# A change to a kernel

A Trainium2 kernel in raw Bass. Each change is traced through the code before it is run; then its result is given, and at the end why.

## The inputs

From the reference program:

~~~python
D_MODEL = 1024
BATCH = 1
SEQ = 256
DEPTH = 2
CHUNK = 64
Q_BLOCK = 128
N_A_LAYERS = DEPTH // 2
N_B_LAYERS = DEPTH - N_A_LAYERS
CONV_WIDTH = 31
D_FF = 4 * D_MODEL
N_HEADS = 8
QK_NOPE_DIM = 128
QK_ROPE_DIM = 64
QK_HEAD_DIM = QK_NOPE_DIM + QK_ROPE_DIM
V_HEAD_DIM = 128
Q_LORA_RANK = 384
KV_LORA_RANK = 256
ROPE_BASE = 10000.0
RMS_EPS = 1e-6
LN_EPS = 1e-5
HEAD_DIM = 64
ROPE_DIM = HEAD_DIM // 4
ROPE_THETA = 500000.0
N_FOX_HEADS = 8
N_DSA_HEADS = 8
N_MOBA_HEADS = D_MODEL // HEAD_DIM
DSA_KV_RANK = 128
DSA_NOPE_DIM = HEAD_DIM - ROPE_DIM
DSA_V_DIM = HEAD_DIM
N_IDX_HEADS = 4
IDX_DIM = 64
DSA_TOPK_MAX = 256
MOBA_BLOCK = 256
MOBA_TOPB_MAX = 3
D_FF_2 = 2816
CONV_WIDTH_2 = 3
MOBA_Q_CHUNK = 16
EPS = 1e-6
N_EVEN = (DEPTH + 1) // 2
N_ODD = DEPTH // 2
FOX_WIDTH = N_FOX_HEADS * HEAD_DIM
DSA_WIDTH = N_DSA_HEADS * HEAD_DIM
EVEN_IN_DIM = sum(EVEN_SIZES)
ODD_IN_DIM = 3 * N_MOBA_HEADS * HEAD_DIM
_drawn_inputs = setup_inputs
def setup_inputs(seed=0):
    out = dict(first_inputs(seed))
    for name, value in second_inputs(seed + 1).items():
        if name != "x":
            out[name + "_2"] = value
    return out
def setup_inputs(seed=0):
    import zlib
    import numpy as np
    out = dict(_drawn_inputs(seed))
    spreads = {}
    factors = {'conv_b_pw1': 2.865,
     'conv_ln_b': 2.749,
     'mla_q_norm_g': 3.315,
     'attn_norm_2': 8.0,
     'ffn_norm_2': 8.0,
     'final_norm_2': 2.91,
     'b_fox_f_2': 5.232,
     'g_ckv_2': 8.0,
     'w_uk_2': 2.951,
     'conv_b_2': 8.0}
    for name, (base, spread) in spreads.items():
        noise = np.random.default_rng([zlib.crc32(name.encode()), seed]).standard_normal(out[name].shape)
        drawn = base * np.exp(spread * noise) if base else spread * noise
        out[name] = __import__('jax').numpy.asarray(drawn.astype(out[name].dtype))
    for name, factor in factors.items():
        out[name] = (out[name] * factor).astype(out[name].dtype)
    return out
~~~

## The kernel

This version passes the check below. Parts that the changes do not touch are left out, as marked.

~~~python
from contextlib import ExitStack
import numpy as np
import concourse.bass as bass
from concourse import mybir
P = 128
D = 1024
T = 256
DC = D // P
TT = T // P
D_FF = 4096
FC = D_FF // P
D_FF2 = 2816
# ... lines 13 to 24 left out
NOPE, ROPE = 128, 64
Q_RANK, KV_RANK = 384, 256
MOBA_HEADS = 16
HD = 64
ROPE2 = 16
IDX_HEADS = 4
TOPK = T // 4
CHUNK = 64
UNIT = 4096
HALF = UNIT // 2
SW = 256.0
SX = 4.0
SF = 1.0
INV = 1.0 / (SW * SX)
INVF = 1.0 / (SW * SF)
# ... lines 40 to 46 left out
EVEN_ITEMS = 21
# ... lines 48 to 50 left out
E_TURN = {n + 2: p for n, p in E_SCORES.items()}
E_OUT = {12: 0, 14: 1, 18: 2, 19: 3, 21: 4, 23: 5, 25: 6, 27: 7}
E_UP = {20: 3, 22: 4, 24: 5, 26: 6}
# ... lines 54 to 64 stand in the diff
SCORES_SLOT = {5: 0, 7: 1, 9: 2, 11: 3, 15: 4, 17: 5, 21: 6, 23: 7}
TURN_SLOT = {n + 2: c for n, c in SCORES_SLOT.items()}
OUT_SLOT = {n + 3: c for n, c in SCORES_SLOT.items()}
# ... lines 68 to 70 left out
def rope_item(n):
    group, r, _ = odd_item(n)
    return 4 * group + r if 0 <= n < ODD_ITEMS and r < 4 else None
ROPE_SLOT = {2: [0], 3: [1, 2], 4: [3]}
for _n in range(6, ODD_ITEMS):
# ... lines 76 to 83 left out
STREAM = [("pw1", 4), ("pw2", 2), ("ff1_0", 8), ("ff2_0", 8), ("kv", 1), ("dq", 1), ("ukv", 1), ("uq", 2),
          ("wo", 2), ("ff1_1", 8), ("ff2_1", 8), ("even", 6), ("oute", 2), ("up_0", 11), ("down_0", 8),
          ("odd", 6), ("outo", 2), ("up_1", 11), ("down_1", 8)]
FIRST = {}
UNITS = 0
for _name, _n in STREAM:
    FIRST[_name] = UNITS
    UNITS += _n
HALVES = 2 * UNITS
# ... lines 93 to 96 left out
SPREAD = {"mla": (1, 2 * FIRST["uq"] + 5, 2)}
def spread(kind, step, last):
    first, g, halves = SPREAD[kind]
# ... lines 100 to 107 left out
VCOL = {}
# ... lines 109 to 115 left out
CCOL = {}
# ... lines 117 to 125 left out
NORM_CHUNKS = dict(NORMS)
# ... lines 127 to 129 left out
    at, found = 0, {}
# ... lines 131 to 195 left out
def conformer_mla_fox_dsa_moba_kernel(nc, w_stream, vec_dram, const_dram, x_dram, pos_dram, out_dram):
    with ExitStack() as ctx:
# ... lines 198 to 201 left out
        staged = sb("staged", [P, 2, UNIT])
# ... lines 203 to 210 left out
        x_hi = sb("x_hi", [P, DC, T], F16)
        x_lo = sb("x_lo", [P, DC, T], F16)
        f_hi = sb("f_hi", [P, FC, T], F16)
# ... lines 214 to 234 left out
        logf_rows = sb("logf_rows", [P, TT, 2, 64])
# ... lines 236 to 241 left out
        LATE_SCALE = stat[:, 2, :]
        g_in = (f_hi[:, FC - DC:FC], f_lo[:, FC - DC:FC])
# ... lines 244 to 246 left out
        pack_hi, pack_lo = pack_weights(f_hi), pack_weights(f_lo)
# ... lines 248 to 250 left out
            "p (r h t) -> p r h t", r=PACK, h=2) for b in (qT, kT) for i in range(2)]
        u_rows = nc.dram_tensor("u_rows", (DC, P, U_ROW), F16, kind="Internal").ap()
        idx16 = idx[:].rearrange("p b n -> p (b n)").bitcast(F16)
# ... lines 254 to 259 stand in the diff
        def v(name, i=0, n=1):
            return vec[:, VCOL[name] + i:VCOL[name] + i + n]
        def k(name, n=None):
# ... lines 263 to 269 left out
        landed = [sem("landed_0"), sem("landed_1")]
        hi_split = sem("hi_split")
        lo_split = sem("lo_split")
# ... lines 273 to 292 left out
        late_ready = sem("late_ready")
# ... lines 294 to 302 left out
        product = {n: sem(f"{n}_product") for n, _ in STREAM}
        drained = {n: sem(f"{n}_drained") for n, _ in STREAM if n not in h_ready}
        u_product = [sem(f"u_{i}_product") for i in range(2)]
# ... lines 306 to 334 left out
        fox_logf = sem("fox_logf")
# ... lines 336 to 364 left out
        KINDS = {
            "mla": dict(heads=HEADS, latent=HEADS, terms=mla_terms, mask=lambda hd: k("mla_mask"), pair=False,
                        scale=float(NOPE + ROPE) ** -0.5, v=lambda hd, t: val[:, t, P * hd:P * hd + P]),
# ... lines 368 to 402 left out
        def _(sp):
            sp.dma_start(h[:], x_dram).then_inc(x_loaded, 16)
            early = CCOL["mla_mask"]
# ... lines 406 to 442 left out
            def early_unit(u):
                sp.wait_ge(lo_split, 2 * u - 2)
                sp.dma_start(staged[:, u % 2, :], w_stream[u]).then_inc(landed[u % 2], 16)
# ... lines 446 to 454 left out
            early_unit(6)
            early_unit(7)
# ... lines 457 to 464 left out
                sp.dma_start(out_dram[:, c, :], xn[:, c, :]).then_inc(stored, 16)
            sp.wait_ge(stored, 16 * DC)
        @block.tensor
# ... lines 468 to 478 stand in the diff
                return last
            def part(name, s, first, end, kc, xh, xl, c):
                for j in range(first, end):
                    out = ps[:, j, 0:T]
                    wh, wl = weights(s, (j * kc + c) * P, P)
                    pe.matmul(out, wh, xh[:, c, :], start=(c == 0), stop=False)
                    pe.matmul(out, wh, xl[:, c, :], start=False, stop=False)
                    last = pe.matmul(out, wl, xh[:, c, :], start=False, stop=(c == kc - 1))
                    if c == kc - 1:
                        last.then_inc(product[name], 1)
            def together(name, n, xh, xl, fresh):
                arrived(2 * FIRST[name] + (n - 1) // 2)
                for c in range(DC):
                    fresh(c)
                    part(name, FIRST[name] % 2, 0, n, DC, xh, xl, c)
            def rows(out, s, o, n, kc, xh, xl, t, fresh=None):
                for c in range(kc):
                    if fresh:
                        fresh(c)
                    wh, wl = weights(s, o + n * c, n)
# ... lines 499 to 509 left out
            def normed(name):
                def fresh(c):
                    pe.wait_ge(x_lo_ready, SPLIT_AT[name] + c + 1)
                return fresh
# ... lines 514 to 562 left out
            def begun(name):
                def fresh(c):
# ... lines 565 to 568 left out
            def hidden(ready, n):
                def fresh(c):
# ... lines 571 to 747 left out
            for half in range(2):
                for t in range(TT):
                    b = bank("ukv", n)
                    for c in range(2):
                        o = HALF + D * c + 512 * half
                        wh, wl = weights(u % 2, o, 512)
                        xh, xl = (y[:, 8 + c, P * t:P * t + P] for y in (f_hi, f_lo))
# ... lines 755 to 840 left out
            def even_out(p):
# ... lines 842 to 852 left out
                pe.wait_ge(drained["even"], 12 if c < 2 else 18)
# ... lines 854 to 859 left out
            def even_up(p):
                i = p - DSA_FIRST
                pe.wait_ge(o_lat, i + 1)
                for e in range(2):
                    pe.matmul(ps[64 * e:64 * e + 64, 7, 0:T], v("w_uv2", HD * (2 * i + e), HD), lats[:, e, :], start=True,
                              stop=True).then_inc(o_up, 1)
            def latent_queries(i):
                pe.wait_ge(turned, ROPE_AT["even"] + 5 + i)
                pe.wait_ge(heads["probsT"], 2 * i + 4)
                for e in range(2):
                    r = slice(64 * e, 64 * e + 64)
# ... lines 871 to 880 stand in the diff
                        if c == (5 if n == 3 else (1, 6)[e]):
                            pe.wait_ge(drained["even"], max(E_SWAP_ITEM[i] + 1, 3))
                            swap("even", i)
                    if n == 5 and c == 2:
                        pe.wait_ge(drained["even"], 4)
                        for t in range(TT):
                            last = pe.transpose(ps[:, 3, 32 * t:32 * t + 32], gate_rows[:, P * t:P * t + P],
                                                cst[32:64, CCOL["ident"] + 32:CCOL["ident"] + 64])
                        last.then_inc(gates_turned, 1)
                    if n in (5, 6) and c == 5:
# ... lines 891 to 907 stand in the diff
                            last = pe.matmul(ps[:, 3, 0:T], logf_rows[:, t, :, :].rearrange("p e h -> p (e h)"),
                                             k("upto")[:, T * t:T * t + T], start=(t == 0), stop=(t == TT - 1))
                        last.then_inc(fox_cum, 1)
                    if n in E_OUT and c == out_at:
                        if E_OUT[n] == 0:
                            pe.wait_ge(ckv_rows, 1)
                        even_out(E_OUT[n])
                    if n in E_LATENT and c == latent_at:
# ... lines 916 to 921 stand in the diff
                        even_turn(E_TURN[n])
                return fresh
            together("even", 3, x_hi, x_lo, begun("attn_0"))
            add_square("attn_0", DC - 1)
            for n in range(3, EVEN_ITEMS):
                if n % 2 == 0:
                    arrived(2 * u0 + n // 2)
                pe.wait_ge(drained["even"], n - 2 if n < 5 else n - 1)
                u, at = u0 + n // 4, HALF * (n // 2 % 2)
                out = ps[:, even_bank(n), 0:T]
                if even_place(n):
                    last = features(out, u % 2, at + D * (n % 2), DC, x_hi, x_lo, even_slot(n))
                else:
                    last = rows(out, u % 2, at, T, DC, x_hi, x_lo, n % 2, even_slot(n))
                last.then_inc(product["even"], 1)
            u0 = FIRST["oute"]
            def mixed(j, b, chunks, fresh=None):
                s, o = (u0 + j // 4) % 2, j % 4 * D
                for i, c in enumerate(chunks):
# ... lines 941 to 943 left out
                    wh, wl = weights(s, o + P * c, P)
                    xh, xl = (y[:, c, :] for y in o_in)
# ... lines 946 to 949 left out
            for j, chunks in enumerate(E_FIRST_PART):
                if j % 2 == 0:
                    arrived(2 * u0 + j // 2)
                if j < 2:
                    pe.wait_ge(drained["even"], EVEN_ITEMS - j)
                else:
                    pe.wait_ge(part_added, j - 1)
                mixed(j, (j + 1) % 2, chunks, even_slot(EVEN_ITEMS + j)).then_inc(part_product, 1)
            for j in range(DC):
# ... lines 959 to 961 left out
                mixed(j, bank("oute", j), rest).then_inc(product["oute"], 1)
            def glu_mlp(layer):
                up, down = f"up_{layer}", f"down_{layer}"
                u0, units = FIRST[up], dict(STREAM)[up]
                def unit(i, s):
                    for j in range(2):
                        pe.wait_ge(lo_split, i * 4 + (2 * (u0 + s) + j + 1))
                        n = 2 * s + j
# ... lines 970 to 981 stand in the diff
                with pe.Fori(1, units // 2) as i:
                    unit(i, 0)
                    unit(i, 1)
                unit(units // 2, 0)
                pe.wait_ge(drained[up], GC)
                pe.sem_inc(drained[down], 2)
                u0 = FIRST[down]
                with pe.Fori(0, dict(STREAM)[down] // 2) as i:
                    for s in range(2):
                        pe.wait_ge(lo_split, i * 4 + (2 * (u0 + s) + 2))
                        pe.wait_ge(drained[down], i * 2 + (s + 1))
                        features(ps[:, s, 0:T], (u0 + s) % 2, 0, GC, f_hi, f_lo,
                                 None if s else hidden(p_lo_ready[layer], GC)).then_inc(product[down], 1)
# ... lines 995 to 1027 left out
            def moba_slot(n):
                def fresh(c):
# ... lines 1030 to 1047 left out
            for n in range(ODD_ITEMS):
# ... lines 1049 to 1058 left out
                last.then_inc(product["odd"], 1)
            u0 = FIRST["outo"]
            for j in range(3):
                if j != 1:
                    arrived(2 * u0 + j // 2)
                if j < 2:
                    pe.wait_ge(drained["odd"], ODD_ITEMS - 1 + j)
                fresh = moba_slot(ODD_ITEMS + j)
                for c in range(DC - 2):
                    fresh(c)
                    part("outo", u0 % 2, j, j + 1, DC, *o_in, c)
            for c in range(DC - 2, DC):
                pe.wait_ge(heads["o_lo"], z + c + 1)
                part("outo", u0 % 2, 0, 3, DC, *o_in, c)
            linear("outo", 4, *o_in, done=3)
# ... lines 1074 to 1077 left out
        def _(act):
            def hi(g, s, at, n=HALF):
                o = HALF * (g % 2)
                if g:
                    act.wait_ge(landed[s], at)
                act.activation(w_hi[:, s, o:o + n], staged[:, s, o:o + n], ACT.Copy, scale=SW).then_inc(hi_split, 1)
# ... lines 1084 to 1090 stand in the diff
                act.wait_ge(landed[g // 2 % 2], 16 * (g // 4 + 1))
                ins = act.activation(w_hi[:, g // 2 % 2, o:o + QUARTER], staged[:, g // 2 % 2, o:o + QUARTER], ACT.Copy,
                                     scale=SW)
                if q == 3:
                    ins.then_inc(hi_split, 1)
# ... lines 1096 to 1099 left out
            def root(name):
                late = name in LATE
                act.wait_ge(summed, NORM_AT[name] + 1)
                if name in BY_TOKEN:
                    o, b = COLUMN.get(name, 0), SUM_BANK.get(name, 6)
                    dst, src = root_col[:, o:o + TT], ps[:, b:b + TT, 0]
                else:
                    dst, src = stat[:, 0, :], STAT
                act.activation(dst, src, ACT.Sqrt, bias=k("input_eps" if late else "rms_eps"),
                               scale=(INV ** -2 if late else 1.0) / (P * NORM_CHUNKS[name])).then_inc(rooted, 1)
            def square_last(name, norm, bank, scale, bias=0.0):
                act.wait_ge(product[name], DC)
                act.wait_ge(m_added, ADDED_AT[norm] + DC - 2)
                act.activation(sq[:, 1, :], ps[:, bank, 0:T], ACT.Square, scale=scale, bias=bias).then_inc(last_squared, 1)
            def begin(name, dst, ready, i, c, ahead=0):
                act.wait_ge(ready, i * 2 + (c + 1 + ahead))
                at = bass.ds(i * 2 + c, 1)
                act.activation(dst[:, at, :], h[:, at, :], ACT.Copy,
                               scale=vec[:, bass.ds(i * 2 + (VCOL["kv_in" if name == "mix_pre_1" else name] + c), 1)]
                               ).then_inc(x_hi_ready, 1)
                act.activation(sq[:, at, :], h[:, at, :], ACT.Square).then_inc(squared, 1)
            def exp_next():
                act.activation(unused[:], k("rms_eps"), ACT.Exp)
            def root_next():
                act.activation(unused[:], k("rms_eps"), ACT.Sqrt)
            def his(name, dst, first=0, end=None):
                base = SCALE_AT[name]
                for c in range(first, end or NORM_CHUNKS[name]):
                    act.wait_ge(scaled, base + c + 1)
                    act.activation(dst[:, c, :], xn[:, c, :], ACT.Copy, scale=SX).then_inc(x_hi_ready, 1)
            def evac(name, n, dst, scale=INV, cols=T):
                act.wait_ge(product[name], n + 1)
                act.activation(dst, ps[:, n % RING, 0:cols], ACT.Copy, scale=scale).then_inc(drained[name], 1)
            def behind(name, norm=None):
# ... lines 1134 to 1140 stand in the diff
                act.wait_ge(product[name], DC)
                split(2 * FIRST[name] + 7)
            def attention(kind, start=0, stop=None):
                spec, s, z = KINDS[kind], A[kind], EARLIER[kind]
                H, latent = spec["heads"], spec["latent"]
                for i in range(start, stop or length(kind)):
                    if i < H:
# ... lines 1148 to 1151 left out
                        for t in range(TT):
                            sl = slice(P * t, P * t + P * (t + 1))
                            last = act.activation(probs[:, i % 3, sl], scores[:, b, sl], ACT.Exp, bias=peak[:, b, 2 + t:3 + t],
# ... lines 1155 to 1157 left out
                    if 0 <= hd < H:
# ... lines 1159 to 1161 left out
                        act.activation(probsT[:, hd % 2, :], ps[:, (6, 2)[hd % 2], 0:SPAN], ACT.Copy).then_inc(
                            s["probsT"], 1)
                    for c, b, hd in ended(kind, i):
                        act.wait_ge(s["out"], z + hd + 1)
                        act.activation(x_hi[:, c, :], ps[:, b, 0:T], ACT.Copy, scale=SX).then_inc(s["o_hi"], 1)
# ... lines 1167 to 1183 left out
            for j in range(DC):
# ... lines 1185 to 1187 left out
                act.activation(m[:, 2 * (j % 2), :], ps[:, 2 * j % RING, 0:T], ACT.Sigmoid, bias=v("b_pw1", DC + j),
                               scale=INV).then_inc(drained["pw1"], 1)
# ... lines 1190 to 1192 left out
                act.activation(glu_parts[:, j % U_RING, 0, TAPS - 1:TAPS - 1 + T], m[:, 2 * (j % 2) + 1, :], ACT.Copy,
                               scale=INV * SX).then_inc(u_hi_ready, 1)
# ... lines 1195 to 1332 left out
            def weighted(i):
# ... lines 1334 to 1336 left out
                act.activation(scores[:, i % 2, :], ps[:, 4 + i % 2, 0:SPAN], ACT.Relu,
                               scale=float(HD) ** -0.5 * float(IDX_HEADS) ** -0.5).then_inc(dots_relu, 1)
            def even_exp(p):
                for e in range(2):
# ... lines 1341 to 1344 left out
                    for t in range(TT):
                        sl = slice(P * t, P * t + P * (t + 1))
# ... lines 1347 to 1349 left out
            def even_turned(p):
                for e in range(2):
# ... lines 1352 to 1354 left out
                    act.activation(probsT[:, e, :], ps[:, (6, 3)[e], 0:SPAN], ACT.Copy).then_inc(heads["probsT"], 1)
            def even_latent(i):
                for e in range(2):
                    act.wait_ge(q_lat, 2 * i + e + 1)
                    act.activation(qlatT[:, 2 * i + e, :], ps[:, (6, 3)[e], 0:T], ACT.Copy).then_inc(q_lat_ready, 1)
            def even_high(p):
# ... lines 1361 to 1364 left out
                act.activation(o_in[0][:, EVEN_PAIRS[p], :], ps[:, 7, 0:T], ACT.Copy, scale=SX).then_inc(heads["o_hi"], 1)
            even_evac(0)
            root("attn_0")
# ... lines 1368 to 1370 left out
            for n in range(4, EVEN_ITEMS + len(E_FIRST_PART)):
                if n <= EVEN_ITEMS:
                    even_evac(n - 1)
                if n == 5:
                    act.wait_ge(gates_turned, 1)
                    for t in range(TT):
                        last = act.activation(gates[:, t, :], ps[:, 3, 32 * t:32 * t + 12], ACT.Copy,
                                              scale=root_col[:, TT + t:TT + t + 1])
                    last.then_inc(gates_ready, 1)
                if n == 6:
# ... lines 1381 to 1398 stand in the diff
                    even_latent(E_LATENT[n])
                if n in E_OUT and dsa_pair(E_OUT[n]):
                    act.wait_ge(heads["out"], 2 * E_OUT[n] + 2)
                    act.activation(lats.rearrange("p e t -> p (e t)"), ps[:, 7, :], ACT.Copy).then_inc(o_lat, 1)
                if n in E_UP:
                    even_high(E_UP[n])
                if n in E_OUT and not dsa_pair(E_OUT[n]):
                    even_high(E_OUT[n])
                for half in E_SPLIT.get(n, ()):
# ... lines 1408 to 1412 left out
            def glu_mlp(layer, last_stage):
                up, down = f"up_{layer}", f"down_{layer}"
                act.wait_ge(product[("oute", "outo")[layer]], DC)
# ... lines 1416 to 1419 left out
                def pair(i, n, parts=(True, True)):
# ... lines 1421 to 1426 left out
                    if new:
                        act.wait_ge(drained[up], i * 4 + (n + 1))
                        wait_from(act, u_drained[layer], i * 4 + (n - 1))
                        act.activation(tmp[:, j, :], pad[:, j, 0:T], ACT.Identity,
                                       bias=vec[:, bass.ds(i * 4 + (VCOL[f"b_cv_{layer}"] + n), 1)],
                                       scale=vec[:, bass.ds(i * 4 + (VCOL[f"taps2_{layer}"] + n), 1)]).then_inc(
                            g_first[layer], 1)
                    if old:
                        act.wait_ge(u_drained[layer], i * 4 + n)
                        act.activation(f_hi[:, bass.ds(i * 4 + (n - 1), 1), :], tmp[:, 3 - j:4 - j, :], ACT.Copy,
                                       scale=SF).then_inc(p_hi_ready[layer], 1)
# ... lines 1438 to 1468 left out
            def odd_evac(n):
# ... lines 1470 to 1477 left out
                act.activation(val[:, r - 4, T * group:T * group + T], ps[:, n % 2, 0:T], ACT.Copy,
                               scale=root_col[:, TT + r - 4:TT + r - 3]).then_inc(drained["odd"], 1)
            def moba_exp(c):
                for hd in (2 * c, 2 * c + 1):
# ... lines 1482 to 1485 left out
                    for t in range(TT):
                        sl = slice(P * t, P * t + P * (t + 1))
# ... lines 1488 to 1490 left out
            def moba_turned(c):
                for hd in (2 * c, 2 * c + 1):
# ... lines 1493 to 1495 left out
                    act.activation(probsT[:, hd % 2, :], ps[:, (6, 3)[hd % 2], 0:SPAN], ACT.Copy).then_inc(heads["probsT"], 1)
            def moba_high(c):
                act.wait_ge(heads["out"], z + 2 * c + 2)
                act.activation(o_in[0][:, c, :], ps[:, 7, 0:T], ACT.Copy, scale=SX).then_inc(heads["o_hi"], 1)
            for n in range(1, ODD_ITEMS + 3):
                if n <= ODD_ITEMS:
                    odd_evac(n - 1)
                if n == 1:
                    root("attn_1")
                    exp_next()
# ... lines 1506 to 1508 left out
                    moba_exp(SCORES_SLOT[n - 1])
                if n in OUT_SLOT:
# ... lines 1511 to 1519 stand in the diff
            root("final")
        @block.gpsimd
        def _(pool):
# ... lines 1523 to 1530 left out
            def scale_gates(layer):
                pool.wait_ge(inverted, NORM_AT[f"ffn2_{layer}"] + 1)
                with pool.Fori(0, GC // 2) as i:
                    for j in range(2):
                        pool.wait_ge(g_silu[layer], i * 2 + (j + 1))
                        pool.tensor_tensor(tmp[:, j, :], tmp[:, j, :], LATE_SCALE, ALU.mult).then_inc(g_normed[layer], 1)
            def divide(kind, first, end):
                s, z = A[kind], EARLIER[kind]
                for hd in range(first, end):
                    pool.wait_ge(s["inv"], z + hd + 1)
                    for t in range(TT):
                        sl = slice(P * t, P * t + P * (t + 1))
                        last = pool.tensor_tensor(probs[:, hd % 3, sl], probs[:, hd % 3, sl],
                                                  peak[:, hd % 2, 6 + t:7 + t].to_broadcast([P, P * (t + 1)]), ALU.mult)
                    last.then_inc(s["norm"], 1)
# ... lines 1546 to 1580 left out
        def _(dve):
# ... lines 1582 to 1588 left out
            def lo(s, e, at, n=HALF):
                o = HALF * e
                dve.wait_ge(hi_split, at)
# ... lines 1592 to 1598 stand in the diff
                if name in BY_TOKEN:
                    o = COLUMN.get(name, 0)
                    dve.reciprocal(root_col[:, o + TT:o + 2 * TT], root_col[:, o:o + TT]).then_inc(inverted, 1)
                    return
                dve.reciprocal(LATE_SCALE if name in LATE else stat[:, 1, :], stat[:, 0, :]).then_inc(inverted, 1)
            def low(name, c, dst):
                dve.wait_ge(x_hi_ready, SPLIT_AT[name] + c + 1)
                dve.scalar_tensor_tensor(dst[1][:, c, :], h[:, c, :], v("kv_in" if name == "mix_pre_1" else name, c),
                                         dst[0][:, c, :], ALU.mult, ALU.subtract).then_inc(x_lo_ready, 1)
            def query_low(c):
                dve.wait_ge(q_in_hi, c + 1)
                dve.scalar_tensor_tensor(x_lo[:, c, :], h[:, c, :], v("mix_pre_1", c), x_hi[:, c, :], ALU.mult,
                                         ALU.subtract).then_inc(q_in_lo, 1)
            def x_lows(name, c, dst):
                dve.wait_ge(x_hi_ready, SPLIT_AT[name] + c + 1)
                dve.scalar_tensor_tensor(dst[1][:, c, :], xn[:, c, :], SX, dst[0][:, c, :], ALU.mult,
                                         ALU.subtract).then_inc(x_lo_ready, 1)
# ... lines 1616 to 1621 left out
            def scale(name, src, gain, dst, lag=1, meanwhile=None):
# ... lines 1623 to 1644 left out
            def evac(name, n, dst, scale=INV):
                dve.wait_ge(product[name], n + 1)
                dve.tensor_scalar(dst, ps[:, n % RING, 0:T], scale, None, ALU.mult).then_inc(drained[name], 1)
# ... lines 1648 to 1656 left out
            def into_m(name, norm):
                u0 = FIRST[name]
                chain(dve.memset(stat[:, 3, :], 0.0))
                for n in range(DC):
                    if n == DC - 1:
                        dve.wait_ge(last_squared, POSTS.index(norm) + 1)
                    if name == "pw2":
                        dve.wait_ge(product[name], n + 1)
# ... lines 1665 to 1668 left out
                    if n < DC - 1:
                        dve.wait_ge(drained[name], n + 1)
                        add_square(m[:, n:n + 1, :], n % 2, ADDED_AT[norm] + n)
                    if n % 2 and n < DC // 2:
# ... lines 1673 to 1687 stand in the diff
                dve.scalar_tensor_tensor(h[:, j, :], ps[:, (j + 1) % 2, 0:T], INV, h[:, j, :], ALU.mult, ALU.add).then_inc(
                    part_added, 1)
            def late_tables(r):
                step(dve.tensor_tensor(tmp[:, 0, :], cos2[:], r, ALU.mult))
                chain(dve.tensor_tensor(tmp[:, 1, :], sin2[:], r, ALU.mult))
            def rope(name, i):
                c_tab, s_tab = (k("cos"), k("sin")) if name == "mla" else (tmp[:, 0, :], tmp[:, 1, :])
                b, c = ROPES[name][i]
                at = ROPE_AT[name] + i
                dve.wait_ge(swapped, at + 1)
                t = tmp[:, 2 + at % 2, :]
                step(dve.tensor_tensor(t, ps[:, swap_bank(name, at), 0:T], s_tab, ALU.mult))
                chain(dve.tensor_tensor(b[:, c, :], b[:, c, :], c_tab, ALU.mult))
                dve.tensor_tensor(b[:, c, :], b[:, c, :], t, ALU.add).then_inc(turned, 1)
            def quarter(g, q):
                o = HALF * (g % 2) + QUARTER * q
                dve.wait_ge(hi_split, g + 1)
                at = (slice(None), g // 2 % 2, slice(o, o + QUARTER))
                ins = dve.scalar_tensor_tensor(w_lo[at], staged[at], SW, w_hi[at], ALU.mult, ALU.subtract)
                if q == 3:
                    ins.then_inc(lo_split, 1)
            def attention(kind):
                spec, s, z = KINDS[kind], A[kind], EARLIER[kind]
                H = spec["heads"]
                for i in range(length(kind)):
                    if i < H:
# ... lines 1714 to 1717 left out
                        for t in range(TT):
                            sl = slice(P * t, P * t + P * (t + 1))
# ... lines 1720 to 1892 left out
            rope("mla", 0)
# ... lines 1894 to 1896 left out
            for i in range(1, 5):
                rope("mla", i)
# ... lines 1899 to 1904 left out
            post("mix_post_1", "mix_1", "ffn_pre_1", (x_hi, x_lo))
            mlp(1)
            u0 = FIRST["even"]
# ... lines 1908 to 1914 stand in the diff
                    dve.wait_ge(dots_added, i)
                for t in range(TT):
                    sl = slice(P * t, P * t + P * (t + 1))
                    last = dve.scalar_tensor_tensor(idx[:, 0, sl], scores[:, i % 2, sl], gates[:, t, HEADS + i:HEADS + i + 1],
                                                    idx[:, 0, sl] if i else k("causal")[:, sl], ALU.mult, ALU.add)
                last.then_inc(dots_added, 1)
            def top8_of(n):
                a, b = idx[:, n % 2, :], idx[:, (n + 1) % 2, :]
                for t in range(TT):
                    sl = slice(P * t, P * t + P * (t + 1))
                    last = step(dve.max(top8[:, t, :], a[:, sl]))
                dve.wait_ge(dve_step, last)
                for t in range(TT):
                    sl = slice(P * t, P * t + P * (t + 1))
                    last = step(dve.match_replace(b[:, sl], top8[:, t, :], a[:, sl], TAKEN))
                dve.wait_ge(dve_step, last)
            def even_peak(p):
                for e in range(2):
# ... lines 1933 to 1936 left out
                    for t in range(TT):
                        sl = slice(P * t, P * t + P * (t + 1))
# ... lines 1939 to 1971 left out
            def forget_last():
# ... lines 1973 to 1975 left out
                for e in range(2):
                    last = step(dve.scalar_tensor_tensor(logf_rows[:, :, e, 32:32 + HEADS], z, 0.0, lost, ALU.min, ALU.subtract))
                dve.wait_ge(dve_step, last)
                for e in range(2):
                    dve.tensor_scalar(logf_rows[:, :, e, 0:HEADS], logf_rows[:, :, e, 32:32 + HEADS], -1.0, None,
                                      ALU.mult).then_inc(fox_logf, 1)
            def decay_parts():
                dve.wait_ge(fox_cum, 1)
                for dst, rows in ((decay_k[:], "key_rows"), (decay_base, "query_rows")):
# ... lines 1985 to 2000 stand in the diff
                if n == 7:
                    invert("g_ckv")
                    forget_last()
                    r = scale_there("g_ckv")
                    dve.scalar_tensor_tensor(kT[:, 5, :], kT[:, 4, :], v("g_ckv"), r, ALU.mult, ALU.mult).then_inc(scaled, 1)
# ... lines 2006 to 2012 stand in the diff
                if n - 1 in E_SCORES:
                    even_invert(E_SCORES[n - 1])
                for i in E_TOP8.get(n, ()):
                    top8_of(i)
                if n in E_UP:
                    even_low(E_UP[n])
# ... lines 2019 to 2023 left out
                for half in E_LOW_SPLIT.get(n, ()):
                    split(2 * u0 + half)
                if n > EVEN_ITEMS:
                    first_part(n - EVEN_ITEMS - 1)
            first_part(len(E_FIRST_PART) - 1)
            into_h("oute", "ffn2_0")
            def glu_mlp(layer):
                up, down = f"up_{layer}", f"down_{layer}"
# ... lines 2032 to 2034 left out
                dve.wait_ge(inverted, NORM_AT[f"ffn2_{layer}"] + 1)
# ... lines 2036 to 2101 left out
            def moba_peak(c):
                for hd in (2 * c, 2 * c + 1):
# ... lines 2104 to 2107 left out
                    for t in range(TT):
                        sl = slice(P * t, P * t + P * (t + 1))
# ... lines 2110 to 2113 left out
            def moba_invert(c):
                for hd in (2 * c, 2 * c + 1):
                    b = hd % 2
                    dve.wait_ge(heads["exp"], z + hd + 1)
                    if c:
                        dve.wait_ge(heads["norm"], z + hd - 1)
                    dve.reciprocal(peak[:, b, 6:8], peak[:, b, 4:6]).then_inc(heads["inv"], 1)
            def moba_low(c):
                dve.wait_ge(heads["o_hi"], z + c + 1)
                dve.scalar_tensor_tensor(o_in[1][:, c, :], ps[:, 7, 0:T], SX, o_in[0][:, c, :], ALU.mult,
                                         ALU.subtract).then_inc(heads["o_lo"], 1)
# ... lines 2125 to 2127 left out
            for n in range(2, ODD_ITEMS + 3):
                for i in ROPE_SLOT.get(n, ()):
                    rope("odd", i)
# ... lines 2131 to 2136 left out
                if n == ODD_ITEMS:
                    moba_low(OUT_SLOT[n])
                if n % 2 == 0 and 4 <= n <= ODD_ITEMS:
                    split(2 * u0 + n // 2 + 2)
# ... lines 2141 to 2146 stand in the diff
            r = scale_there("final")
            for c in range(DC):
                dve.scalar_tensor_tensor(xn[:, c, :], h[:, c, :], v("final", c), r, ALU.mult,
# ... lines 2150 to 2156 left out
def stream_of(a):
# ... lines 2158 to 2162 left out
    def fill(name, chunks, per_unit, first=0):
# ... lines 2164 to 2169 left out
    first, gate = woven(a["conv_w_pw1"][0])
    fill("pw1", [x for g, y in zip(gate, first) for x in (g, y)], 4)
    fill("pw2", columns(a["conv_w_pw2"][0]), 4)
    for layer in range(2):
# ... lines 2174 to 2203 left out
    for layer in range(2):
# ... lines 2205 to 2221 left out
    for layer in range(2):
# ... lines 2223 to 2260 left out
~~~

## The check

Each version is built for the chip and then run in the instruction-level simulator with its race detector on. The run must end, and the outputs must be finite and agree with the reference within bounds. A version can fail by a data race, a semaphore race, a deadlock, NaN or inf, wrong values, a read of memory that it has not written, or a refusal by the build. The simulator fills memory that was never written with NaN and refuses most reads of bytes that still belong to an earlier tile.

## Change 1, to the kernel above

~~~diff
--- before.py
+++ after.py
@@ -54,11 +54,13 @@
 E_LATENT = {15: 0, 17: 1, 19: 2, 21: 3}
 E_SWAP = {3: [0], 4: [1, 2], 5: [3], 14: [4], 15: [5], 16: [6], 19: [7]}
 E_SWAP_ITEM = (0, 1, 2, 3, 13, 14, 15, 18)
-E_SPLIT = {5: [4], 7: [5], 9: [6], 11: [7], 13: [8], 15: [9], 16: [10, 11], 18: [12], 20: [13], 22: [14], 24: [15]}
-E_LOW_SPLIT = {5: [4], 7: [5], 9: [6], 11: [7], 13: [8], 15: [9], 17: [10, 11], 19: [12], 21: [13], 23: [14], 25: [15]}
+E_SPLIT = {5: [4], 7: [5], 9: [6], 11: [7], 13: [8], 15: [9], 16: [10, 11], 18: [12], 20: [13], 22: [14], 24: [15], 26: [16],
+           27: [17]}
+E_LOW_SPLIT = {5: [3], 6: [4], 8: [5], 10: [6], 11: [7], 13: [8], 16: [9], 17: [10, 11], 19: [12], 21: [13], 23: [14], 25: [15],
+               27: [16, 17]}
 E_FIRST_PART = [[0, 1, 2, 4], [0, 1, 2, 4], [0, 1, 2, 4, 5], [0, 1, 2, 4, 5], [0, 1, 2, 4, 5, 6], [0, 1, 2, 4, 5, 6],
                 [0, 1, 2, 4, 5, 6, 7]]
-E_TOP8 = {8: (0, 1, 2), 9: (3,), 10: (4, 5), 12: (6, 7)}
+E_TOP8 = {8: (0, 1), 9: (2,), 10: (3, 4), 12: (5, 6, 7)}
 def dsa_pair(p):
     return DSA_FIRST <= p < FOX_LAST
 ODD_ITEMS = 24
@@ -254,6 +256,9 @@
         TAP_COLS = PACKS * PACK * DC
         taps_hi, taps_lo, copies16 = (idx16[:, 0:TAP_COLS], idx16[:, TAP_COLS:2 * TAP_COLS],
                                       idx16[:, 2 * TAP_COLS:2 * TAP_COLS + CPART * PACK])
+        early = [[b.rearrange("p c t -> p (c t)") for b in parts]
+                 for parts in ((x_hi[:], x_lo[:]), (f_hi[:, DC:2 * DC], f_hi[:, 2 * DC:3 * DC]))]
+        EARLY = {2 * FIRST[f"up_{layer}"] + e: early[e] for layer in range(2) for e in range(2)}
         ps = ctx.enter_context(nc.psum_tensor("ps", [P, 8, 512], F32))
         STAT = ps[:, 7, 0:T]
         SPREAD_SCALE = ps[:, 6, 0:T]
@@ -468,11 +473,12 @@
         def _(pe):
             def weights(s, o, n):
                 return w_hi[:, s, o:o + n], w_lo[:, s, o:o + n]
-            def features(out, s, o, kc, xh, xl, fresh=None):
+            def features(out, s, o, kc, xh, xl, fresh=None, home=None):
                 for c in range(kc):
                     if fresh:
                         fresh(c)
-                    wh, wl = weights(s, o + P * c, P)
+                    at = slice(o + P * c, o + P * c + P)
+                    wh, wl = (home[0][:, at], home[1][:, at]) if home else weights(s, o + P * c, P)
                     pe.matmul(out, wh, xh[:, c, :], start=(c == 0), stop=False)
                     pe.matmul(out, wh, xl[:, c, :], start=False, stop=False)
                     last = pe.matmul(out, wl, xh[:, c, :], start=False, stop=(c == kc - 1))
@@ -871,10 +877,8 @@
                     pe.matmul(ps[:, (6, 3)[e], 0:T], vec[r, VCOL["w_uk2"] + P * i:VCOL["w_uk2"] + P * i + P], qT[r, 4 + i, :],
                               start=True, stop=True).then_inc(q_lat, 1)
             def even_slot(n):
-                up_at, scores_at, turn_at, out_at, latent_at = (1, 3, 5, 3, 5) if n < EVEN_ITEMS else (0, 1, 3, 2, 1)
+                up_at, scores_at, turn_at, out_at, latent_at = (1, 3, 5, 3, 5) if n < EVEN_ITEMS else (2, 1, 3, 2, 1)
                 def fresh(c):
-                    if n in E_UP and c == up_at:
-                        even_up(E_UP[n])
                     if n == 3 and c == 3:
                         spread_scale("attn_0", inverted, NORM_AT["attn_0"] + 1)
                     for e, i in enumerate(E_SWAP.get(n, ())):
@@ -891,17 +895,17 @@
                         pe.wait_ge(turned, ROPE_AT["even"] + 3)
                         dot(2 * n - 10)
                         dot(2 * n - 9)
-                    if n == 6 and c == 2:
+                    if n == 6 and c == 1:
                         pe.wait_ge(late_ready, 1)
                         sums("g_ckv")
                     if n == 7 and c == 1:
                         spread_scale("g_ckv", inverted, NORM_AT["g_ckv"] + 1)
-                    if n == 8 and c == 1:
+                    if n == 8 and c == 4:
                         pe.wait_ge(scaled, SCALE_AT["g_ckv"] + 1)
                         for t in range(TT):
                             last = pe.transpose(ps[:, 7, P * t:P * t + P], kT[:, 5, P * t:P * t + P], k("ident"))
                         last.then_inc(ckv_turned, 1)
-                    if n == 8 and c == 6:
+                    if n == 8 and c == 2:
                         pe.wait_ge(gates_ready, 1)
                         pe.wait_ge(fox_logf, 1)
                         for t in range(TT):
@@ -916,6 +920,8 @@
                         latent_queries(E_LATENT[n])
                     if n in E_SCORES and c == scores_at:
                         even_scores(E_SCORES[n])
+                    if n in E_UP and c == up_at:
+                        even_up(E_UP[n])
                     if n in E_TURN and c == turn_at:
                         if E_TURN[n] == 0:
                             pe.wait_ge(fox_cum_ready, 2)
@@ -970,12 +976,14 @@
                         sl = (u0 + s) % 2
                         first = isinstance(i, int) and i == 0 and n == 0
                         wait_from(pe, drained[up], i * 4 + (n - 1))
-                        features(ps[:, j, 0:T], sl, 2 * j * DC * P, DC, *g_in,
-                                 normed(f"ffn2_{layer}") if first else None).then_inc(product[up], 1)
+                        early_unit = isinstance(i, int) and i == 0 and s == 0
+                        home, o = (EARLY[2 * u0 + j], 0) if early_unit else (None, 2 * j * DC * P)
+                        features(ps[:, j, 0:T], sl, o, DC, *g_in, normed(f"ffn2_{layer}") if first else None,
+                                 home).then_inc(product[up], 1)
                         if first:
                             sums(f"ffn2_{layer}")
                         wait_from(pe, u_drained[layer], i * 4 + (n - 1))
-                        features(ps[:, 2 + j, 0:T], sl, (2 * j + 1) * DC * P, DC, *g_in).then_inc(u_product[layer], 1)
+                        features(ps[:, 2 + j, 0:T], sl, o + D, DC, *g_in, None, home).then_inc(u_product[layer], 1)
                 pe.wait_ge(h_ready[("oute", "outo")[layer]], DC - RING + 1)
                 unit(0, 0)
                 unit(0, 1)
@@ -1084,7 +1092,11 @@
             def split(g):
                 if g == 0:
                     act.wait_ge(landed_early, 16)
-                if g < HALVES:
+                if g in EARLY:
+                    o = HALF * (g % 2)
+                    act.wait_ge(landed[g // 2 % 2], 16 * (g // 4 + 1))
+                    act.activation(EARLY[g][0], staged[:, g // 2 % 2, o:o + HALF], ACT.Copy, scale=SW).then_inc(hi_split, 1)
+                elif g < HALVES:
                     hi(g, g // 2 % 2, 16 * (g // 4 + (g > 0)), USED.get(g, HALF))
             def quarter(g, q):
                 o = HALF * (g % 2) + QUARTER * q
@@ -1134,7 +1146,7 @@
                 for n in range(DC):
                     if norm:
                         begin(norm, g_in[0], h_ready[name], 0, n)
-                    if n % 2 and n < (DC // 2 if norm else DC - 1):
+                    if n % 2 and n < DC - 1 and not norm:
                         act.wait_ge(product[name], n + 1)
                         split(2 * FIRST[name] + n // 2 + 4)
             def last_behind(name):
@@ -1381,18 +1393,18 @@
                     squares("g_ckv", kT[:, 4:5], lambda c: act.wait_ge(normed_rows, 1))
                     weighted(0)
                     weighted(1)
+                    root("g_ckv")
                     act.wait_ge(forget_sum, 1)
                     act.activation(logf[:, 2, :], logf[:, 1, :], ACT.Exp, scale=-1.0).then_inc(forget_parts, 1)
                 if n == 7:
-                    root("g_ckv")
                     act.wait_ge(forget_sum, 2)
                     act.activation(logf[:, 1, :], logf[:, 3, :], ACT.Ln).then_inc(forget_parts, 1)
                     weighted(2)
                     weighted(3)
+                    exp_next()
                 if n == 8:
                     act.wait_ge(ckv_turned, 1)
                     act.activation(ckvt[:].rearrange("p t r -> p (t r)"), ps[:, 7, 0:T], ACT.Copy).then_inc(ckv_rows, 1)
-                    exp_next()
                 if n - 1 in E_SCORES:
                     even_exp(E_SCORES[n - 1])
                 if n in E_LATENT:
@@ -1511,9 +1523,12 @@
                     moba_high(OUT_SLOT[n])
                 if n % 2 and 3 <= n < ODD_ITEMS:
                     split(2 * u0 + (n - 3) // 2 + 4)
+                if n == ODD_ITEMS:
+                    split(2 * u0 + ODD_ITEMS // 2 + 3)
                 if n in TURN_SLOT:
                     moba_turned(TURN_SLOT[n])
-            split(2 * u0 + ODD_ITEMS // 2 + 3)
+            for e in range(2):
+                split(2 * FIRST["outo"] + 4 + e)
             root_next()
             behind("outo", "ffn2_1")
             glu_mlp(1, True)
@@ -1592,7 +1607,12 @@
                 dve.scalar_tensor_tensor(w_lo[:, s, o:o + n], staged[:, s, o:o + n], SW, w_hi[:, s, o:o + n],
                                          ALU.mult, ALU.subtract).then_inc(lo_split, 1)
             def split(g):
-                if g < HALVES:
+                if g in EARLY:
+                    o = HALF * (g % 2)
+                    dve.wait_ge(hi_split, g + 1)
+                    dve.scalar_tensor_tensor(EARLY[g][1], staged[:, g // 2 % 2, o:o + HALF], SW, EARLY[g][0], ALU.mult,
+                                             ALU.subtract).then_inc(lo_split, 1)
+                elif g < HALVES:
                     lo(g // 2 % 2, g % 2, g + 1, USED.get(g, HALF))
             def invert(name):
                 dve.wait_ge(rooted, NORM_AT[name] + 1)
@@ -1673,15 +1693,12 @@
                         split(2 * u0 + n // 2 + 4)
                 dve.wait_ge(drained[name], DC)
             def into_h(name, norm):
-                u0 = FIRST[name]
                 for n in range(DC):
                     dve.wait_ge(product[name], n + 1)
                     dve.scalar_tensor_tensor(h[:, n, :], ps[:, n % RING, 0:T], INV, h[:, n, :], ALU.mult,
                                              ALU.add).then_inc(h_ready[name], 1)
                     if n:
                         low(norm, n - 1, g_in)
-                    if n % 2 and n < DC // 2:
-                        split(2 * u0 + n // 2 + 4)
                 low(norm, DC - 1, g_in)
             def first_part(j):
                 dve.wait_ge(part_product, j + 1)
@@ -1908,7 +1925,6 @@
             heads = A["even"]
             invert("attn_0")
             late_tables(scale_there("attn_0"))
-            dve.tensor_copy(LATE_SCALE, SPREAD_SCALE).then_inc(late_ready, 1)
             def weigh(i):
                 dve.wait_ge(dots_relu, i + 1)
                 if i:
@@ -1985,16 +2001,12 @@
                     dve.tensor_scalar(dst, ps[:, 3, 0:T], cst[:, CCOL[rows]:CCOL[rows] + 1],
                                       cst[:, CCOL[rows] + 1:CCOL[rows] + 2], ALU.mult, ALU.add).then_inc(fox_cum_ready, 1)
             for n in range(3, EVEN_ITEMS + len(E_FIRST_PART)):
-                if n == 4:
-                    rope("even", 1)
-                    split(2 * u0 + 3)
-                    rope("even", 2)
-                else:
-                    for i in E_SWAP.get(n, ()):
-                        rope("even", i)
-                if n == 5:
+                for i in E_SWAP.get(n, ()):
+                    rope("even", i)
+                if n == 3:
+                    dve.tensor_copy(LATE_SCALE, SPREAD_SCALE).then_inc(late_ready, 1)
+                if n == 6:
                     forget_first()
-                if n == 6:
                     weigh(0)
                     weigh(1)
                     forget_middle()
@@ -2006,7 +2018,7 @@
                     weigh(2)
                     weigh(3)
                     dve.wait_ge(dots_added, IDX_HEADS)
-                if n == 9:
+                if n == 8:
                     decay_parts()
                 if n in E_SCORES:
                     even_peak(E_SCORES[n])
@@ -2141,6 +2153,8 @@
                 if n in OUT_SLOT and n != ODD_ITEMS:
                     moba_low(OUT_SLOT[n])
             split(2 * u0 + ODD_ITEMS // 2 + 3)
+            for e in range(2):
+                split(2 * FIRST["outo"] + 4 + e)
             into_h("outo", "ffn2_1")
             glu_mlp(1)
             invert("final")
~~~

### Trace

1. The hunks, in order.
 - E_SPLIT gains 26:[16], 27:[17]. E_LOW_SPLIT moves halves 3 to 6 and 9 and gains 27:[16,17]. E_TOP8 is regrouped.
 - EARLY: homes for two halves per layer, `x_hi/x_lo` and `f_hi[8:16]/f_hi[16:24]`.
 - PE `features` gains `home`.
 - `even_slot`: even_up moves later. `sums("g_ckv")` goes from c==2 to 1. In item 8 the ckv transpose goes from c==1 to 4 and the fox sum from c==6 to 2.
 - PE `unit` reads the homes.
 - Act `split` writes hi homes; `behind` splits only without a norm.
 - Act items 6 to 8: root("g_ckv") and exp_next move earlier.
 - Act and DVE odd: two more splits before `behind`/`into_h`.
 - DVE `split` writes lo homes; `into_h` loses its splits.
 - DVE even: the LATE_SCALE copy moves after rope 0; half 3 to n=5; forget_first to n=6; decay_parts to n=8.

2. Numbers of the stream. FIRST is pw1 0, pw2 4, ff1_0 6, ff2_0 14, kv 22, dq 23, ukv 24, uq 25, wo 27, ff1_1 29, ff2_1 37, even 45, oute 51, up_0 53, down_0 64, odd 72, outo 78, up_1 80. EARLY keys are 106, 107, 160, 161. Is every half split once, in order? On Act for layer 0, the even tables give 90+4..90+17 = 94..107. `behind` formerly gave 102+4 and 102+5 = 106, 107, and now gives none. The count is kept. For odd, the last is 144+12+3 = 159, then 156+4 = 160 and 161, formerly given by `behind`. DVE matches: 93 at n=5, 94 at 6, up to 106 and 107 at n=27. The loop ends at 21+7-1 = 27, so both are reached.

3. Landing waits. Half 106: unit 53, slot 1, `16 * (g // 4 + 1)` = 16·27; units 1,3,..,53 are 27. Half 160: slot 0, 16·41; units 0..80 even are 41. Same as the generic formula. Closed.

4. Shapes of the homes. x_hi flattens to 8·256 = 2048 = HALF. PE with `home` uses o=0 for the gate and o+D=1024 for the up part, ending at 2048. Without home, `2 * j * DC * P` + D equals `(2*j+1)*DC*P`. Closed.

5. Is x_hi still read when Act writes half 106 at n=26? The last reader is item 20, and Act passed `even_evac(20)` at n=21 on product["even"]. oute reads `o_in`, which is written by even_high from item 12 on while x_hi is still the projection's input, so it is another buffer. Writers of `f_hi[8:24]` ahead of the even layer stand in left-out lines. In glu_mlp, chunk 8 of f_hi is written only after u_drained counts far beyond unit(0,0). Nothing printed contradicts the homes.

6. DVE half 3 now comes at n=5. PE item 6 has `arrived(2*u0+3)`. DVE n=5 first does rope 3, whose swap PE issues inside item 5, before item 6. No cycle. Half 4 at DVE n=6 serves PE item 8. DVE n=6 waits on the forget chain and dots_relu, which come from PE items 5 and 6 and from Act n=6, all before item 8.

7. Act n=6: root("g_ckv") waits for `summed`, given by PE item 6 c==1, which needs late_ready (DVE n=3) and Act's squares, issued before the root. `forget_sum` 1 comes from the forget chain at DVE n=6, whose weigh(0) and weigh(1) need relus that Act issued before. No cycle in what is printed.

8. LATE_SCALE copy after rope 0: could PE overwrite bank 6 first? `sums("g_ckv")` still waits for late_ready. Whether a swap uses bank 6 lies in `swap_bank`, which is left out, so this stays open.

9. Item 8 on PE. The fox sum now comes first:
 `if n == 8 and c == 2: pe.wait_ge(gates_ready, 1); pe.wait_ge(fox_logf, 1)`, then matmuls whose stationary operand is `logf_rows[:, t, :, :]`, both e rows.
 Who writes them? DVE forget_last at n=7:
 `for e in range(2): dve.tensor_scalar(logf_rows[:, :, e, 0:HEADS], ...).then_inc(fox_logf, 1)`.
 This makes two increments. The first, for e=0, brings fox_logf to 1. The write for e=1, columns 0:8 of `logf_rows[:, :, 1, :]`, brings it to 2. Does a wait for 1 cover the second?

10. The version before has the same wait of 1, so what ordered it? Its item 8 at c==1 had `pe.wait_ge(scaled, SCALE_AT["g_ckv"] + 1)`. DVE increments `scaled` on the kT[:, 5] instruction, issued after forget_last(). The Trainium skill's PSUM page calls the VectorE queue strict FIFO and says engine-attached updates fire on completion, so that wait stood behind both logf writes. The fox sum at c==6 came after it on PE. Now `scaled` is waited for at c==4, after the c==2 matmuls.

11. Does another PE wait before item 8, c==2 cover the e=1 write?
 - gates_ready comes from Act n=5.
 - drained["even"] ≥ 7 for item 8 counts Act's evacuations, and even_evac(6) precedes Act's n=7 work.
 - `arrived` for half 4 waits on lo_split, which DVE gives at n=6, before forget_last at n=7. The next half, 5, comes at DVE n=8.
 - spread_scale("g_ckv") in item 7 waits on `inverted`, given by `invert("g_ckv")` before forget_last().
 - A scores block at item 8, if any, has scores_at = 3, after c==2.
 - At c==1 of item 8 nothing is left; E_SWAP, E_LATENT and E_UP have no 8.
 No printed wait reaches the second write. PE reads `logf_rows[:, :, 1, 0:8]` with only the e=0 write ordered. This is a read against an unordered write in SBUF on every schedule, independent of whether the timing shows it.

12. Remaining places. DVE decay_parts at n=8 waits for fox_cum, from PE item 8 c==2, which needs only DVE n=7 work: no cycle. PE c==4 needs `scaled`, from DVE n=7. Act n=8 waits for ckv_turned from PE c==4. E_TOP8 keeps rounds 0..7 in order. E_LOW_SPLIT 9 at n=16 precedes PE item 18.

13. Weighing. The stream counts, landing waits and home shapes close, and no printed cycle appears. The certain fault is the fox sum moved ahead of the `scaled` wait that had covered the second of two fox_logf increments. It is met in item 8 of the even layer, ahead of any use of the EARLY homes. The open point of step 8 would also be a data race. The forecast is a data race on logf_rows.

Verdict before the run: it fails with a data race (chance of passing: 5 in 100).

### Result

The version failed with a data race.

~~~text
RaceCondition: Single-core race (core 0)
READ(logf_rows) without proper synchronization with prior op WRITE(logf_rows) which is DVE instruction #649, but this READ is only synchronized with DVE instructions through #648.
Prior Instruction I-10974 : DVE TensorScalarPtr out=[dt.float32@logf_rows_set+64:[[256, 128], [128, 2], [1, 8]]] in=[dt.float32@logf_rows_set+96:[[256, 128], [128, 2], [1, 8]], -1] op0=AluOpType.mult reverse0=False op1=AluOpType.bypass reverse1=False apply_transpose=False is_tensor_scalar_addr=False is_scalar_tensor_tensor=False is_tensor_tensor_scan=False negate_second_output=False  update:S[fox_logf]++1
Current Instruction I-4207 :  PE Matmult wait:S[fox_logf]>=1 out=[dt.float32@ps_set+1536:[[4096, 128], [1, 256]]] in=[dt.float32@cst_set+1923:[[2450, 128], [1, 256]], dt.float32@logf_rows_set:[[256, 128], [1, 128]]] start_tensor_calc=True stop_tensor_calc=False tile_size=(128, 128) tile_position=(0, 0) 
~~~

## Trying a fix

Step 9 of the trace found this fault. DVE #649 is the `TensorScalarPtr` at `logf_rows_set+64`, the e=1 write and second `fox_logf` increment; PE's `Matmult` I-4207 waits for `S[fox_logf]>=1` only. The wait has to count both increments.

~~~diff
--- before.py
+++ after.py
@@ -908,5 +908,5 @@
                     if n == 8 and c == 2:
                         pe.wait_ge(gates_ready, 1)
-                        pe.wait_ge(fox_logf, 1)
+                        pe.wait_ge(fox_logf, 2)
                         for t in range(TT):
                             last = pe.matmul(ps[:, 3, 0:T], logf_rows[:, t, :, :].rearrange("p e h -> p (e h)"),
~~~

Both increments come from the loop that ends `forget_last()` at DVE n=7, so the wait for 2 covers both writes and is reached. DVE n=7 needs nothing printed from PE item 8, so no cycle appears, and the early fox sum stays. What remains is what the first fault may hide: the reordered banks 3, 6 and 7, the EARLY homes, whose other users are partly left out, and the odd layer's two added splits. Chance of passing: 77 in 100.

The patched version passed the check.

The pass confirms that the wait for 2 closes the reported race in the simulator, and that no further fault stops the changed kernel there; the patched version was not run on a chip. The patch cures the fault. It gives up only the chance for the fox sum to start between the two `fox_logf` increments, and keeps the whole reordering. No other printed place needs mending.

## Why change 1 failed

The rule comes from the message and the code: a wait must reach the count of the last write that it has to cover. Before the change the wait of 1 was just as short, but PE had already passed the wait on `scaled`, which DVE increments after `forget_last()`. On a chip the engines are ordered only through semaphores, as the Trainium skill's overview says, so PE could read the stale e=1 columns. Whether it would in a given run was not run.

The trace in hindsight. The forecast was right. Steps 9 to 11 decided it, and they hold. Step 5 rested on left-out writers of `f_hi`, and step 8 on the left-out `swap_bank`. The pass of the patched version, which differs only in the wait count, settles both for the simulator, along with the cycle checks of steps 6, 7 and 12; the possible second race of step 8 is not reported in that version.

To carry over. When a block is moved ahead of another wait on the same engine, check that the waits still ahead of it cover every write that it reads, because the wait it now precedes may have covered one that its own wait count does not reach.
